# A change to a kernel

A Trainium2 kernel in raw Bass. Each change is traced through the code before it is run; then its result is given, and at the end why.

## The inputs

From the reference program:

~~~python
D_MODEL = 2048
BATCH = 1
SEQ = 256
DEPTH = 1
CTX_LEN = 256
GRID_W = 64
N_MIXERS = 3
MIXER_NA = 0
MIXER_GMLP = 1
MIXER_CONV = 2
NA_HEADS = 16
HEAD_DIM = D_MODEL // NA_HEADS
WIN_H = 8
WIN_W = 16
QROWS = 2
GM_WIDTH = 2 * D_MODEL
GM_GROUPS = 16
GM_GROUP_DIM = GM_WIDTH // GM_GROUPS
GM_CHUNK = 128
FFN_DIM = 5504
N_MOD = 6
EPS = 1e-6
H_A = 8
DQK_A = 128
DV_A = 256
D_A = H_A * DV_A
QK_A = H_A * DQK_A
CHUNK = 64
CONV_K = 4
H_B = 16
D_NOPE = 128
D_ROPE = 64
D_HQK = D_NOPE + D_ROPE
D_VB = 128
D_B = H_B * D_VB
Q_LORA = 512
KV_LORA = 512
Q_BLOCK = 128
ROPE_THETA = 10000.0
NEG_INF = -1e30
SPLIT_SIZES = (QK_A, QK_A, D_A, D_A, H_A, H_A, D_A, Q_LORA, KV_LORA, D_ROPE, D_B, D_MODEL, D_MODEL)
N_IN = sum(SPLIT_SIZES)
_drawn_inputs = setup_inputs
def setup_inputs(seed=0):
    out = dict(first_inputs(seed))
    for name, value in second_inputs(seed + 1).items():
        if name != "x":
            out[name + "_2"] = value
    return out
def setup_inputs(seed=0):
    import zlib
    import numpy as np
    out = dict(_drawn_inputs(seed))
    spreads = {}
    factors = {'norm_mix_g': 8.0,
     'b_ada': 2.739,
     'na_q_g': 8.0,
     'na_k_g': 8.0,
     'na_rpb': 8.0,
     'ffn_conv_b': 8.0,
     'norm_g_2': 8.0,
     'mlstm_norm_g_2': 8.0,
     'q_lat_g_2': 8.0,
     'kv_lat_g_2': 8.0,
     'q_norm_g_2': 8.0,
     'k_norm_g_2': 8.0}
    for name, (base, spread) in spreads.items():
        noise = np.random.default_rng([zlib.crc32(name.encode()), seed]).standard_normal(out[name].shape)
        drawn = base * np.exp(spread * noise) if base else spread * noise
        out[name] = __import__('jax').numpy.asarray(drawn.astype(out[name].dtype))
    for name, factor in factors.items():
        out[name] = (out[name] * factor).astype(out[name].dtype)
    return out
~~~

## The kernel

This version passes the check below. Parts that the changes do not touch are left out, as marked.

~~~python
import numpy as np
import concourse.bass as bass
import concourse.mybir as mybir
F32 = mybir.dt.float32
F32R = mybir.dt.float32r
I32 = mybir.dt.int32
ALU = mybir.AluOpType
ACT = mybir.ActivationFunctionType
AX = mybir.AxisListType.X
T = 256
D = 2048
KC = 16
KB = 1024
NEG = -1.0e30
EPS = 1e-6
ADA_W = 1024
NRAW = 5
FIRST = (156, 160, 164, 168, 186, 195, 199, 203)
NCH = 8
NSPL = 3
NB = 4
TOKENS = ("v", "v2", "mv", "sig", "silu", "out", "mix", "mixb", "wa", "wb", "lat", "qr", "qn", "kn", "wo", "down0",
          "down1", "wout")
TWO_PI = 2 * np.pi
MAGIC = 12582912.0
def turn_parts():
    parts, rem = [], TWO_PI
    for bits in (5, 17):
        parts.append(float(np.round(rem * 2.0 ** bits) / 2.0 ** bits))
        rem -= parts[-1]
    return parts + [float(np.float32(rem))]
TURN = turn_parts()
SECOND = ((("sig", 0), ("sig", 1), ("sig", 2),
# ... lines 34 to 38 left out
UP_PASS = ((0, 22, 0, 22), (22, 43, 22, 21))
class Waits:
    def __init__(self, engine):
        self.engine, self.seen = engine, {}
    def wait_ge(self, sem, val):
        if val > self.seen.get(id(sem), 0):
            self.seen[id(sem)] = val
            self.engine.wait_ge(sem, val)
class Chain:
    def __init__(self, sem):
        self.sem, self.n = sem, 0
    def up(self):
        self.n += 1
        return 1
def mat_tiles(w, segs, k0=0, nk=KC):
    width = sum(s[1] for s in segs)
    step = max(1, 1024 // width)
    return [("mat", w, k, min(step, k0 + nk - k), segs) for k in range(k0, k0 + nk, step)]
def chunk_tiles(c):
    return [("chunk", "w_ada", k, 2, [(256 * c, 256), (D + 256 * c, 256)]) for k in range(0, KC, 2)]
def ada_tiles(col):
    return [("ada", "w_ada", k, 1, [(col, ADA_W)]) for k in range(KC)]
def weave(a, b):
    out, n = [], 0
    for i, t in enumerate(a):
        out.append(t)
        while n < len(b) and n * len(a) < (i + 1) * len(b):
            out.append(b[n])
            n += 1
    return out
def products():
    out = []
    def add(name, g, w, segs, k0=0, nk=KC):
        out.append((name, g, k0, nk, mat_tiles(w, segs, k0, nk)))
# ... lines 73 to 91 left out
    for g in range(4):
        add("mqk", g, "w_in", [(256 * g, 256), (1024 + 256 * g, 256)])
        add("mv", g, "w_in", [(2048 + 512 * g, 512)])
    cols = {"sig": 4096, "silu": 6160, "out": 9296, "mix": 11344}
    parts = {"qr": ("w_uq", 192, 128, 64), "qn": ("w_uq", 192, 0, 128), "kn": ("w_ukv", 256, 0, 128),
             "v2": ("w_ukv", 256, 128, 128)}
    for name, g in SECOND:
        if name in cols:
            add(name, g, "w_in", [(cols[name] + 512 * g, 512)])
        else:
            w, per, c0, n = parts[name]
# ... lines 103 to 111 left out
class Step:
    def __init__(self, kind, n, p=-1, k=0, m=0, c=0, opens=False, closes=False, first=False, last=False):
        self.kind, self.n, self.p, self.k, self.m, self.c = kind, n, p, k, m, c
        self.opens, self.closes, self.first, self.last = opens, closes, first, last
class Program:
    def __init__(self):
# ... lines 118 to 132 left out
        plan += rest[:n_wo]
        last = [t for c in range(5 * D, 6 * D, ADA_W) for t in ada_tiles(c)]
        up = rest[n_wo:n_wo + up0]
        plan += up[:8] + weave(up[8:-8], last) + up[-8:] + rest[n_wo + up0:]
        self.plan = plan
        self.mat_at = [i for i, t in enumerate(plan) if t[0] == "mat"]
# ... lines 139 to 146 left out
        self.landed, count, before = [], [0] * slots, [None] * slots
# ... lines 148 to 182 left out
    def idle(self, name, n):
        for i in range(n):
            self.at[name, i, 0] = len(self.steps)
            self.steps.append(Step("idle", len(self.steps)))
    def early(self, c):
        for half in range(2):
            self.at["early", c, half] = len(self.steps)
            self.steps.append(Step("early", c, k=half))
    def done(self, name, g):
        p = self.of[name, g]
        return self.tile0[p] + len(self.prods[p][4])
    def put(self, where, plus, job, key, phase, uses=0):
        self.side[self.at[where] + plus].append((job, key, phase, uses))
    def count(self):
        n, u = {}, 0
        for pieces in self.side:
            for job, key, phase, uses in pieces:
                if (job, phase) not in n:
                    n[job, phase] = 0
                self.order[job, key, phase] = n[job, phase]
                n[job, phase] += 1
                if uses:
                    self.use[job, key, phase] = u
                    u += uses
def schedule():
    P = Program()
# ... lines 209 to 211 left out
    for phase in range(3):
# ... lines 213 to 217 left out
        for phase in range(3):
# ... lines 219 to 231 left out
        after = ("v", 1, 0) if g == 0 else ("q", g + 1, 0) if g < 7 else ("wo", 0, 0)
# ... lines 233 to 249 left out
            plus = ((2, 3, 4, 5, 6, 7, 15, 16, 18, 19), (20, 21, 22, 23, 24, 25, 32, 33, 34, 35))
        if g == 1:
            plus = ((21, 22, 23, 24, 25, 26, 31, 32, 33, 34), (35, 36, 37, 38, 39, 40, 45, 46, 47, 48))
        if g == 7:
            plus = ((1, 1, 2, 2, 3, 3, 5, 6, 7, 7), (8, 8, 9, 9, 10, 10, 12, 13, 13, 14))
        for hh in range(2):
            for phase, n in enumerate(plus[hh]):
                P.put(after, n, "attn", 2 * g + hh, phase, (2, 0, 0, 0, 0, 0, 2, 0, 1, 0)[phase])
    place = {}
    for s, step in enumerate(P.steps):
        if step.kind == "mat" and step.opens:
            place[step.m] = s
    ends = [i for i, t in enumerate(P.plan) if t[0] == "ada" and t[2] == KC - 1]
    for a in range(8):
        m = next(P.index[i] for i in range(ends[a], len(P.plan)) if P.plan[i][0] == "mat")
        s = P.at["wo", a - 3, 0] if a in (4, 5) else place[m - 2] + 8
        P.side[s].append(("ada_red", a, 0, 1 if a < 4 else 2))
        P.side[s + 1].append(("ada_red", a, 1, 0))
    def turned(name, g, at, plus):
        P.put(at, plus, "turned", (name, g), 0, 1)
        P.put(at, plus + 1, "turned", (name, g), 1)
    def residual(name, nxt, plus, norm):
        for g in range(4):
            at, n = ((name, g + 1, 0), plus) if g < 3 else (nxt, 0 if norm else plus)
            P.put(at, n, "res", (name, g), 0)
            if norm:
                P.put(at, n, "square", (norm, g), 0)
                if g == 2:
                    P.put(at, n + 3, "presum", norm, 0)
    def normed(z, at, nxt):
        P.put(at, 0, "warm", z, 0)
        P.put(at, 0, "norm", z, 0)
        for i in range(3):
            P.put(at, 0, "scale", (z, i), 0)
        for i, n in enumerate((-1, -1, -1, 0, 2, 4, 6, 8)):
            where, plus = (at, 0) if n < 0 else (nxt, n)
            P.put(where, plus, "turned", ("x" + z, i), 0, 2 if i == 0 else 1)
            P.put(where, plus, "turned", ("x" + z, i), 1)
            if i < 5:
                P.put(where, plus, "scale", (z, i + 3), 0)
    residual("wo", ("tail", 0, 0), 4, "f")
    P.put(("wo", 2, 8), 0, "gain", "f", 0)
    normed("f", ("tail", 0, 0), ("up", 0, 0))
    for g in range(43):
        nxt = ("down0", 0, 0) if g == 21 else ("down1", 0, 0) if g == 42 else ("up", max(g + 1, 2), 0)
        for phase, n in enumerate((0, 1, 2, 3, 4, 7, 10, 12)):
            P.put(nxt, n + 3 * (g == 1), "up_out", g, phase)
    residual("down0", ("up", 22, 0), 1, None)
    residual("down1", ("tail2", 0, 0), 0, "h")
    normed("h", ("tail2", 0, 0), ("lat", 0, 0))
    P.put(("up", 4, 14), 0, "rope", 0, 0)
    P.put(("up", 6, 14), 0, "rope", 1, 0)
    P.put(("up", 8, 14), 0, "rope", 2, 0)
    for phase, n in enumerate((0, 1, 2, 8, 9)):
        P.put(("mqk", 0, 0), n, "small", 0, phase, phase in (1, 3))
    for z, nxt in enumerate((("lat", 1, 0), ("small", 0, 0))):
        for phase, n in enumerate((0, 1, 2)):
            P.put(nxt, n, "lat", z, phase)
        for i in range(2):
            turned(f"lat{z}", i, nxt if z == 0 else ("mqk", 0, 0), 5 + i)
    for g in range(4):
        P.put(("mv", g, 0), 0, "m_conv", g, 0)
        for j in range(4):
            P.put(("mv", g, 0), 1 + j, "m_conv", g, 1 + j)
        P.put(("mv", g, 0), 6, "m_conv", g, 5)
        after = ("mqk", g + 1, 0) if g < 3 else ("sig", 0, 0)
        P.put(after, 0, "mv_out", g, 0)
        for hh in range(2):
            for phase, n in enumerate((1, 2, 3, 4, 6, 7, 9, 11)):
                uses = (2, 0, 0, 0, 2, 0, 0, 0)[phase]
                P.put(after, 16 * hh + n, "mlstm", 2 * g + hh, phase, uses)
    seq = list(SECOND)
    after = {x: seq[i + 1] for i, x in enumerate(seq[:-1])}
    after[seq[-1]] = ("mixb", 0)
    for x in seq:
        name, g = x
        nxt = (*after[x], 0)
        if name in ("sig", "silu", "out"):
            P.put(nxt, 0, "gate", x, 0)
            P.put(nxt, 1, "gate", x, 1)
        elif name == "mix":
            P.put(nxt, 0, "mix", x, 0)
        elif name == "qr":
            P.put(nxt, 0, "qr_out", g, 0)
        elif name == "v2":
            P.put(nxt, 0, "v2_out", g, 0)
        else:
            for phase, n in enumerate((0, 1, 5, 6)):
                P.put(nxt, n, name + "_out", g, phase, 3 * (phase == 2))
        if name == "kn":
            base = P.at[nxt] + 9
            for hh in range(4):
                step = 9 if g < 3 else 8
# ... lines 343 to 353 left out
    for g in range(4):
        nxt = ("wb", g + 1, 0) if g < 3 else ("wout", 0, 0)
        P.put(nxt, 0, "wb_out", g, 0)
        for i in range(2):
            turned("y", 2 * g + i, nxt, 4 + 2 * i)
        P.put(("wout", g + 1, 0) if g < 3 else ("end", 0, 0), 0, "out", g, 0)
    P.count()
    return P
SEMS = ("energy", "energy_row", "energy_sq", "rx", "early", "ada_sel", "cond", "const", "xload", "cload", "pad", "bias0", "bias1", "convw", "pos", "stored", "silu_c", "hi", "lo", "used",
# ... lines 363 to 370 left out
def build(nc, I, out):
    P = schedule()
    plan, steps = P.plan, P.steps
    base = 16512
    def at(name, shape, dt, kb):
        return nc.alloc_sbuf_tensor_at(name, shape, dt, offset=base + int(kb * KB))
    S = {n: nc.alloc_semaphore("s_" + n) for n in SEMS}
    s_raw = [nc.alloc_semaphore(f"s_raw{i}") for i in range(NRAW + len(FIRST))]
    raw = [at(f"raw{i}", [128, 1024], F32, 4 * i) for i in range(NRAW)]
    raw += [at(f"first{i}", [128, 1024], F32, kb) for i, kb in enumerate(FIRST)]
    wh = [at(f"wh{i}", [128, 1024], F32R, 20 + 4 * i) for i in range(NSPL)]
    wl = [at(f"wl{i}", [128, 1024], F32R, 32 + 4 * i) for i in range(NSPL)]
    X = at("X", [128, KC, T], F32, 44)
    XT = at("XT", [128, 2, D], F32, 44)
    ada_acc = [at(f"ada_acc{i}", [128, ADA_W], F32, 60 + 4 * i) for i in range(2)]
    CSP = at("CSP", [128, KC, 32], F32, 60)
    AR = [at(f"AR{i}", [128, 512], F32, 62 + 2 * i) for i in range(2)]
    used = [68]
    def const(name, shape, dt=F32):
        n = int(np.prod(shape[1:])) * 4
        t = at(name, shape, dt, used[0])
        used[0] += ((n + 31) // 32 * 32) / KB
        assert used[0] <= 74, (name, used[0])
        return t
# ... lines 395 to 404 left out
    MOD = const("MOD", [128, 6, KC])
    MODC = const("MODC", [128, 2, KC])
    bada = const("bada", [128, 6, KC])
    CS = const("CS", [128, 2, KC])
# ... lines 409 to 426 left out
    RQ = const("RQ", [128, 2, 8])
# ... lines 428 to 434 left out
    CV = const("CV", [128, 3, 8])
# ... lines 436 to 438 left out
    DIAG = at("DIAG", [128, 4, 128], F32, 74)
    XHL = at("XHL", [128, 2, KC, 512], F32R, 76)
    XC = at("XC", [128, KC, T], F32, 140)
    OHL = at("OHL", [128, 2, KC, T], F32R, 140)
    QB = [at(f"QB{i}", [128, 2, T], F32, 172 + 10 * i) for i in range(2)]
    KBf = [at(f"KB{i}", [128, 2, 512], F32, 174 + 10 * i) for i in range(2)]
    VB = [at(f"VB{i}", [128, 4, T], F32, 178 + 10 * i) for i in range(2)]
    SB = [at(f"SB{i}", [128, 512], F32, 192 + 2 * i) for i in range(2)]
    BH = [at(f"BH{i}", [128, 6, 64], F32, 196 + 1.5 * i) for i in range(2)]
    PT = at("PT", [128, 4, T], F32, 199)
    SQ = [at(f"SQ{i}", [128, 512], F32, 203 + 2 * i) for i in range(2)]
    RX = at("RX", [128, 512], F32, 190)
    RV = [at(f"RV{i}", [128, 512], F32, 180 + 2 * i) for i in range(2)]
    ESQ = [at(f"ESQ{i}", [128, 512], F32, 164 + 2 * i) for i in range(4)]
    NT = [at(f"NT{i}", [128, 4, T], F32, 172 + 4 * i) for i in range(2)]
    MT = [at(f"MT{i}", [128, T], F32, 180 + i) for i in range(6)]
    padt = at("padt", [120, 2, 128], F32, 192)
    rpbt = at("rpbt", [120, 2, 31], F32, 194)
    GATE = {"wo": at("G1", [128, D], F32, 108), "down0": at("G2", [128, D], F32, 192)}
    GATE["down1"] = GATE["down0"]
    RTMP = at("RTMP", [128, 2, 512], F32, 182)
    HN = {"f": at("HNF", [128, 2, D], F32, 124), "h": at("HNH", [128, 2, D], F32, 166)}
    MTF = [at(f"MTF{i}", [128, 2, T], F32, 186 + 2 * i) for i in range(2)]
    FHL = at("FHL", [128, KC, 2, T], F32R, 76)
    HID = at("HID", [128, 2, 22, T], F32R, 108)
    fcw = at("fcw", [128, 86, 3], F32, 152)
    fcb = at("fcb", [128, 86], F32, 153.25)
    CA = [at(f"CA{i}", [128, 2, T], F32, 154 + 2 * i) for i in range(2)]
    UP = [at(f"UP{i}", [128, 2, T], F32, 158 + 2 * i) for i in range(2)]
    CE = [at(f"CE{i}", [128, T], F32, 162 + i) for i in range(2)]
    HHL = at("HHL", [128, 2, KC, T], F32R, 76)
    LAT = at("LAT", [128, 2, 2, 4, T], F32R, 108)
    HA = at("HA", [128, 2, D], F32, 124)
    OB = at("OB", [128, 2, D], F32, 140)
    MQK = [at(f"MQK{i}", [128, 4, T], F32, 156 + 4 * i) for i in range(2)]
    MV = [at(f"MV{i}", [128, 2, 2, T + 1], F32, 164 + 5 * i) for i in range(2)]
    LQN = [at(f"LQN{i}", [128, 4, T], F32, 156 + 16 * i) for i in range(2)]
    LKN = [at(f"LKN{i}", [128, 4, T], F32, 160 + 16 * i) for i in range(2)]
    LV = [at(f"LV{i}", [128, 2, 512], F32, 164 + 16 * i) for i in range(2)]
    LQR = [[at(f"LQR{i}{n}", [128, 2, T], F32, kb) for n, kb in enumerate(kbs)] for i, kbs in enumerate(((168, 74), (184, 205)))]
    LKR = [at(f"LKR{i}", [128, 2, T], F32, 170 + 16 * i) for i in range(2)]
    LTMP = at("LTMP", [128, 2, 512], F32, 174)
    LJUNK = at("LJUNK", [128, 2, 512], F32, 192)
    MA = at("MA", [128, 2, 128], F32, 185)
    ME = at("ME", [128, 384], F32, 186)
    MP = at("MP", [128, 384], F32, 188)
    MSQ = at("MSQ", [128, 2, T], F32, 189.5)
    LS = at("LS", [128, 3, 128], F32, 188)
    LP = at("LP", [128, 3, 128], F32, 189.5)
    QKT = at("QKT", [128, 2, 4, 128], F32, 191)
    QRT = at("QRT", [128, 2, 4, 64], F32, 195)
    QRR = at("QRR", [128, 2, 4, 64], F32, 197)
    RT = at("RT", [128, 2, 4, 64], F32, 199)
    KRH = at("KRH", [128, 2, 4, 64], F32, 201)
    RA, RB = (at(f"R{n}", [128, 2, 2, 64], F32, 203 + i) for i, n in enumerate("AB"))
    KRR, KR1, KR2, KROT = (at(f"KR{n}", [128, 2, 64], F32, kb) for n, kb in zip("R12T", (205, 205.5, 206, 207)))
    KRF = at("KRF", [64, T], F32, 186)
# ... lines 496 to 498 left out
    CSN = [at(f"CSN{i}", [128, 2, 32], F32, 188.5 + i / 2) for i in range(2)]
    GROW = at("GROW", [128, T], F32, 196)
    RG = [at(f"RG{i}", [128, 2, 512], F32, 60 + 4 * i) for i in range(2)]
    VHL = at("VHL", [128, 2, KC, T], F32R, 156)
    WHL = at("WHL", [128, 2, KC, T], F32R, 76)
    GA = at("GA", [128, 2, D], F32, 108)
    GB = at("GB", [128, 2, D], F32, 124)
    PG = [nc.alloc_psum_tensor(f"PG{i}", [128, 2, 512], F32) for i in range(2)]
    PS = [nc.alloc_psum_tensor(f"PS{i}", [128, 512], F32) for i in range(NB)]
    PX = PS[3]
    pad_dram = nc.dram_tensor("pad_rpb", [16 * 15 * 128 + 256], F32)
    def xready(z, k):
        u = use("turned", ("x" + z, k // 2), 0)
        return emptied(u + k) if k < 2 else emptied(u)
    def bank(u):
        return PS[u % NB]
    def use(job, key, phase, more=0):
        return P.use[job, key, phase] + more
    def emptying(u):
        return S[f"side{u % NB}"]
    def free(u):
        return emptying(u), u // NB + (u % NB < 3)
    def full(u):
        return S["side"], u + 1
    def emptied(u):
        return emptying(u), u // NB + 1 + (u % NB < 3)
    def nth(job, key, phase):
        return P.order[job, key, phase] + 1
    def turn(name, g):
        return g if name == "k" and g < 2 else P.of[name, g] + 1
    def out_sem(name, g):
        if name == "q" and g < 2:
            return S[f"side{g + 1}"]
        return S[f"out{turn(name, g) % 2}"]
    def out_done(name, g):
        return out_sem(name, g), turn(name, g) // 2 + 1
    def result(name, g):
        return PG[turn(name, g) % 2]
    def q_result(g):
        return PS[g + 1][:, :] if g < 2 else result("q", g)[:, 0, :]
    def product_done(name, g):
        if name in ("q", "k") and g < 2:
            n = (("k", 0), ("k", 1), ("q", 0), ("q", 1)).index((name, g))
            return (S["early"], n + 1) if n < 3 else (S["used"], KC)
        return S["used"], P.done(name, g)
    def q_squares(g):
        return ESQ[g] if g < 2 else SQ[0]
    def k_squares(g, j):
        return ESQ[2 + j] if g == 1 else SQ[j]
    def mod_done(z, c):
        return S["mod_lo"], nth("mod", (z, c), 1)
    def gate_cols(name, g):
        return GATE[name][:, 512 * g:512 * g + 512]
    def gate_done(name, g):
        return emptied(use("ada_red", (4 if name == "wo" else 6) + g // 2, 0, g % 2))
    spreads = sorted((u, x) for x, u in P.use.items()
                     if (x[0], x[2]) == ("k_mul", 0))
    def diag_nth(job, key):
        job = {"k": "k_mul"}.get(job, job)
        return [x[:2] for _, x in spreads].index((job, key)) + 1
    def flat(a):
        return a.rearrange("p a n -> p (a n)")
    def quad(a):
        return a.rearrange("p (a c) n -> p a (c n)", a=2)
    def two(a):
        return a.rearrange("p (a n) -> p a n", a=2)
    def cols4(a, g):
        return a[:, :, 512 * g:512 * g + 512]
    turns = {"lat0": (LTMP, LAT[:, 0, :, :, :], "lat0", glat[:, 0, :]), "lat1": (LTMP, LAT[:, 1, :, :, :], "lat1", glat[:, 1, :]),
             "ha": (HA, VHL, "ha", mg), "ob": (OB, WHL, "ob", None), "y": (GA, VHL, "y", None),
             "xf": (HN["f"], FHL[:, :, :, :].rearrange("p k a t -> p a k t"), "f", A1[:, 0, :]), "xh": (HN["h"], HHL, "h", g2)}
    def rev(tile, off, dims):
        return bass.AP(tile, off + 63, dims + [[-1, 64]])
    def raw_of(i):
        t = plan[i]
        return raw[P.slot[i]][:, 0:t[3] * sum(s[1] for s in t[4])]
    def weights(step):
        t = P.prods[step.p][4][step.m - P.tile0[step.p]]
        n = sum(s[1] for s in t[4])
        m = step.m % NSPL
        return (x[m][:, step.c * n:step.c * n + n] for x in (wh, wl))
    def norm_source(z, j):
        return (XC if z == "c" else X)[:, 4 * j:4 * j + 4, :]
    def rx(z):
        return RX[:, T:2 * T] if z == "c" else RX[:, 0:T]
    def mod_to(z, c):
        o = T * (z == "c")
        return XHL[:, 0, c, o:o + T], XHL[:, 1, c, o:o + T]
    def shift(z, c):
        return (MOD if z == "x" else MODC)[:, 0, c:c + 1]
# ... lines 589 to 593 left out
    def sync(sp):
# ... lines 595 to 597 left out
        for i, (kind, name, k, nk, segs) in enumerate(plan):
            j = P.slot_before[i]
            if j is not None:
                n = P.index[j]
                if plan[j][0] == "mat":
                    w.wait_ge(S["lo"], n + 1)
                elif plan[j][0] == "chunk":
                    w.wait_ge(S["ada_pe"], n + 1)
# ... lines 606 to 620 left out
    def gpsimd(po):
# ... lines 622 to 624 left out
        for dst, src in consts:
            po.dma_start(dst[tuple(slice(None) for _ in dst.shape)], I[src]).then_inc(S["const"], 16)
        po.memset(padt[:, :, :], 0.0).then_inc(S["pool"], 1)
        w.wait_ge(S["pool"], 3)
# ... lines 629 to 678 left out
    def tensor(pe):
        w = Waits(pe)
        def chunk(n):
# ... lines 682 to 689 left out
            for kk in range(2):
                k = 2 * t + kk
                p0 = 32 * (k % 4)
                end = pe.matmul(PX[p0:p0 + 32, :], CSP[:, k, :], src[:, 512 * kk:512 * kk + 512], start=k < 4,
                                stop=k >= KC - 4, skip_group_check=True)
            end.then_inc(S["ada_pe"], 1)
        def early(c, half):
            w.wait_ge(S["lo"], 2 * c + 2)
            if c == 0:
                w.wait_ge(S["rx"], 1)
            k0, k1 = 2 * c, 2 * c + 1
            order = [(j, (k0,)) for j in range(4)] + [(j, (k1,)) for j in range(4)] + [(j, (k0, k1)) for j in range(4, 8)]
            for n in range(4) if half == 0 else range(4, 12):
                j, ks = order[n]
                for k in ks:
                    w.wait_ge(S["lo"], k + 1)
                    w.wait_ge(*mod_done("x", k))
                    w.wait_ge(*mod_done("c", k))
                    hi, lo = wh[k % NSPL], wl[k % NSPL]
                    t = 512 if j < 4 else T
                    dst = PG[j // 2][:, j % 2, :] if j < 4 else PS[j // 2 - 1][:, T * (j % 2):T * (j % 2) + T]
                    cols = slice(128 * j, 128 * j + 128)
                    pe.matmul(dst, hi[:, cols], XHL[:, 0, k, 0:t], start=k == 0 and (j < 4 or j % 2 == 0), stop=False,
                              skip_group_check=True)
                    pe.matmul(dst, hi[:, cols], XHL[:, 1, k, 0:t], start=False, stop=False, skip_group_check=True)
                    end = pe.matmul(dst, lo[:, cols], XHL[:, 0, k, 0:t], start=False, stop=k == KC - 1,
                                    skip_group_check=True)
                if c == NCH - 1 and n in (5, 7, 9):
                    end.then_inc(S["early"], 1)
            if half:
                end.then_inc(S["used"], 2)
        def operands(name, k):
            if name in ("q", "k", "v"):
                w.wait_ge(*mod_done("x", k))
                if name != "q":
                    w.wait_ge(*mod_done("c", k))
                n = T if name == "q" else 2 * T
                return XHL[:, 0, k, 0:n], XHL[:, 1, k, 0:n]
            if name == "wo":
                w.wait_ge(*emptied(use("attn", k, 8)))
                return OHL[:, 0, k, :], OHL[:, 1, k, :]
            if name == "up":
                w.wait_ge(*xready("f", k))
                return FHL[:, k, 0, :], FHL[:, k, 1, :]
            if name in ("down0", "down1"):
                w.wait_ge(S["h_lo"], k + 22 * (name == "down1") + 1)
                return HID[:, 0, k, :], HID[:, 1, k, :]
            if name in ("qr", "qn", "v", "kn", "v2"):
                z = name in ("v2", "kn")
                w.wait_ge(*emptied(use("turned", (f"lat{int(z)}", k // 2), 0)))
                return LAT[:, int(z), 0, k, :], LAT[:, int(z), 1, k, :]
            if name == "wa":
                w.wait_ge(*emptied(use("turned", ("ha", k // 2), 0)))
                return VHL[:, 0, k, :], VHL[:, 1, k, :]
            if name == "wb":
                w.wait_ge(*emptied(use("turned", ("ob", k // 2), 0)))
                return WHL[:, 0, k, :], WHL[:, 1, k, :]
            if name == "wout":
                w.wait_ge(*emptied(use("turned", ("y", k // 2), 0)))
                return VHL[:, 0, k, :], VHL[:, 1, k, :]
            w.wait_ge(*xready("h", k))
            return HHL[:, 0, k, :], HHL[:, 1, k, :]
        def product(step):
            name, g, k0, nk, tiles = P.prods[step.p]
            t = turn(name, g)
            ps = PG[t % 2]
            if step.opens:
                w.wait_ge(S["lo"], step.m + 1)
            if step.first:
                w.wait_ge(S[f"out{t % 2}"], t // 2)
                if (name, g) == ("up", 0):
                    w.wait_ge(S[f"out{(t + 1) % 2}"], (t + 1) // 2)
            xh, xl = operands(name, step.k)
            hi, lo = weights(step)
            if name == "up":
                for j in range(hi.shape[1] // 128):
                    cols = slice(128 * j, 128 * j + 128)
                    dst = PG[(t + j % 2) % 2][:, j // 2, :] if g == 0 else ps[:, j, :]
                    pe.matmul(dst, hi[:, cols], flat(FHL[:, step.k, :, :]), start=step.first, stop=False, skip_group_check=True)
                    end = pe.matmul(dst[:, 0:T], lo[:, cols], xh, start=False, stop=step.last, skip_group_check=True)
            elif name in TOKENS:
                n = hi.shape[1]
                per = 512 // n
                for j in range(xh.shape[1] // 128):
                    dst, cols = ps[:, j // per, n * (j % per):n * (j % per) + n], slice(128 * j, 128 * j + 128)
                    pe.matmul(dst, xh[:, cols], hi, start=step.first and j % per == 0, stop=False, skip_group_check=True)
                    pe.matmul(dst, xl[:, cols], hi, start=False, stop=False, skip_group_check=True)
                    end = pe.matmul(dst, xh[:, cols], lo, start=False, stop=step.last, skip_group_check=True)
            else:
                n = xh.shape[1]
                per = 512 // n
                for j in range((hi.shape[1] + 127) // 128):
                    c0, c1 = 128 * j, min(128 * j + 128, hi.shape[1])
                    dst = ps[0:c1 - c0, j // per, n * (j % per):n * (j % per) + n]
                    pe.matmul(dst, hi[:, c0:c1], xh, start=step.first and j % per == 0, stop=False, skip_group_check=True)
                    pe.matmul(dst, hi[:, c0:c1], xl, start=False, stop=False, skip_group_check=True)
                    end = pe.matmul(dst, lo[:, c0:c1], xh, start=False, stop=step.last, skip_group_check=True)
            if step.closes:
                end.then_inc(S["used"], 1)
        def spread(u, n):
            w.wait_ge(*free(u))
            pe.matmul(bank(u)[:, 0:128 * n], ones[:, :], flat(DIAG[:, 0:n, :]), start=True, stop=True).then_inc(S["side"], 1)
        def piece(job, key, phase):
            u = P.use.get((job, key, phase), 0)
            ps = bank(u)
            if (job, phase) == ("energy", 1):
                z, j = key
                w.wait_ge(S["pool"], 2)
                w.wait_ge(S["energy_sq"], nth("energy", key, 0))
                for ch in range(4):
                    o = T * (z == "c")
                    end = pe.matmul(PS[0][32 * ch:32 * ch + 32, o:o + T], ones[:, 0:32], NT[j % 2][:, ch, :],
                                    start=z == "x" and j == 0, stop=j == 3, skip_group_check=True)
                end.then_inc(S["energy"], 1)
            elif (job, phase) == ("rx", 1):
                w.wait_ge(S["energy_row"], 1)
                pe.matmul(PS[1][:, :], ones[:, :], AR[1][:, :], start=True, stop=True).then_inc(S["energy"], 1)
            elif (job, phase) == ("rows", 1):
                w.wait_ge(*const_done)
                w.wait_ge(S["ada_row"], key + 1)
                w.wait_ge(S["energy_row"], 1)
                if key:
                    w.wait_ge(S["gain"], key)
                for b in range(4):
                    end = pe.matmul(PS[0][:, 2 * b:2 * b + 2], AR[key % 2][:, 128 * b:128 * b + 128], sel[:, :],
                                    start=b == 0, stop=b == 3, skip_group_check=True)
                end.then_inc(S["ada_sel"], 1)
            elif (job, phase) == ("ada_red", 0):
# ... lines 818 to 825 left out
                for b in range(8):
                    end = pe.matmul(ps[:, b:b + 1], ada_acc[key % 2][:, 128 * b:128 * b + 128], ones[:, 0:1],
                                    start=b == 0, stop=b == 7, skip_group_check=True)
                end.then_inc(S["side"], 1)
            elif (job, phase) == ("q_out", 1):
                w.wait_ge(S["q_sq"], key + 1)
                w.wait_ge(*free(u))
                for n in range(4):
                    end = pe.matmul(ps[:, n:n + 1], q_squares(key)[:, 128 * n:128 * n + 128], m128, start=n == 0, stop=n == 3,
                                    skip_group_check=True)
                end.then_inc(S["side"], 1)
            elif (job, phase) == ("k_sum", 0):
# ... lines 838 to 840 left out
                for n in range(4):
                    end = pe.matmul(ps[:, n:n + 1], k_squares(g, j)[:, 128 * n:128 * n + 128], m128, start=n == 0, stop=n == 3,
                                    skip_group_check=True)
                end.then_inc(S["side"], 1)
            elif (job, phase) == ("k_mul", 0):
                w.wait_ge(S["diag"], diag_nth("k", key))
                spread(u, 4)
            elif job == "warm":
                p = P.of["up" if key == "f" else "lat", 0]
                t = p + 1
                m = P.tile0[p]
                w.wait_ge(S["lo"], m + 1)
                w.wait_ge(S[f"out{t % 2}"], t // 2)
                for n in range(28):
                    pe.matmul(PG[t % 2][:, 0, :], wh[m % NSPL][:, 0:128], wh[m % NSPL][:, 0:512], start=True, stop=True)
            elif job == "attn":
                h, g = key, key // 2
# ... lines 858 to 873 left out
                elif phase == 8:
# ... lines 875 to 878 left out
                    for kc in range(4):
                        end = pe.matmul(ps[:, 0:256], VB[b][:, kc, 128 * hh:128 * hh + 128], PT[:, kc, :], start=kc == 0,
                                        stop=kc == 3)
                    end.then_inc(S["side"], 1)
            elif (job, phase) == ("small", 1):
                w.wait_ge(S["kr_raw"], 1)
                w.wait_ge(*free(u))
                for n in range(2):
                    end = pe.transpose(ps[:, 64 * n:64 * n + 64], KRF[:, 128 * n:128 * n + 128], ident[0:64, 0:64])
                end.then_inc(S["side"], 1)
            elif (job, phase) == ("small", 3):
                w.wait_ge(S["gate_d"], 1)
                w.wait_ge(*free(u))
                for n, (row, c) in enumerate(((0, 0), (0, 128), (4, 0), (4, 128))):
                    end = pe.transpose(ps[:, 8 * n:8 * n + 8], gates[:, row, c:c + 128], ident[0:8, 0:8])
                end.then_inc(S["side"], 1)
            elif job == "mlstm":
                h, g = key, key // 2
                hh, b = h % 2, g % 2
                if phase == 0:
                    w.wait_ge(*emptied(use("small", 0, 3)))
                    w.wait_ge(S["gate_d"], 1)
                    w.wait_ge(*free(u))
                    pe.matmul(ps[:, 0:T], ident[:, h:h + 1].to_broadcast([128, 128]), GROW[:, :], start=True,
                              stop=True).then_inc(S["side"], 1)
                    q, k = MQK[b][:, hh, :], MQK[b][:, 2 + hh, :]
                    w.wait_ge(S["m_qk"], g + 1)
                    w.wait_ge(*free(u + 1))
                    pe.matmul(bank(u + 1)[:, 0:256], k[:, 0:128], q, start=True, stop=False, skip_group_check=True)
                    pe.matmul(bank(u + 1)[:, 256:384], k[:, 128:256], q[:, 128:256], start=False, stop=True,
                              skip_group_check=True).then_inc(S["side"], 1)
                elif phase == 4:
                    w.wait_ge(*emptied(use("mlstm", h, 0, 1)))
                    w.wait_ge(*out_done("mv", g))
                    w.wait_ge(S["mv_ones"], 2)
                    w.wait_ge(*free(u))
                    pe.matmul(ps[:, 0:T + 1], MP[:, 0:128], MV[b][:, 0, hh, :], start=True,
                              stop=True).then_inc(S["side"], 1)
                    w.wait_ge(*free(u + 1))
                    pe.matmul(bank(u + 1)[:, 0:T + 1], MP[:, 128:256], MV[b][:, 0, hh, :], start=True, stop=False)
                    pe.matmul(bank(u + 1)[:, 0:T + 1], MP[:, 256:384], MV[b][:, 1, hh, :], start=False,
                              stop=True).then_inc(S["side"], 1)
            elif (job, phase) == ("turned", 0):
# ... lines 922 to 927 left out
                elif name == "ob":
                    w.wait_ge(S["gated"], P.order["gate", ("out", i // 2), 1] + 1)
                elif name in ("xf", "xh"):
                    for n in range(2):
                        w.wait_ge(S[f"scaled{n}"], nth("scale", (name[1], i), 0))
                else:
                    w.wait_ge(S["y"], 2 * (i // 2) + 2)
                w.wait_ge(*free(u))
                apart = name in ("xf", "xh") and i == 0
                for ch in range(2):
                    if apart and ch:
# ... lines 939 to 963 left out
            elif job == "mla":
                h, g = key, key // 4
                hh, b = h % 4, g % 2
                if phase == 0:
# ... lines 968 to 972 left out
                    qr, kr = LQR[b][hh % 2][:, hh // 2, :], LKR[b][:, hh // 2, :]
                    pe.matmul(ps[:, 0:256], qn[:, 128:256], kn, start=True, stop=False, skip_group_check=True)
                    pe.matmul(ps[:, 0:256], qr[:, 128:256], kr, start=False, stop=False, skip_group_check=True)
                    pe.matmul(ps[:, 256:384], qn[:, 0:128], kn[:, 0:128], start=False, stop=False, skip_group_check=True)
                    pe.matmul(ps[:, 256:384], qr[:, 0:128], kr[:, 0:128], start=False, stop=True,
                              skip_group_check=True).then_inc(S["side"], 1)
                elif phase == 5:
                    w.wait_ge(S["l_exp"], h + 1)
                    w.wait_ge(*free(u))
                    for n, blk in enumerate((2, 0, 1)):
                        end = pe.transpose(ps[:, 128 * n:128 * n + 128], LS[:, blk, :], ident[:, :])
                    end.then_inc(S["side"], 1)
                elif phase == 7:
# ... lines 986 to 988 left out
                    v = LV[b][:, :, 128 * hh:128 * hh + 128]
                    pe.matmul(ps[:, 0:128], LP[:, 0, :], v[:, 0, :], start=True, stop=False, skip_group_check=True)
                    pe.matmul(ps[:, 128:256], LP[:, 1, :], v[:, 0, :], start=False, stop=False, skip_group_check=True)
                    pe.matmul(ps[:, 128:256], LP[:, 2, :], v[:, 1, :], start=False, stop=True,
                              skip_group_check=True).then_inc(S["side"], 1)
        for s, step in enumerate(steps):
            if step.kind == "chunk":
# ... lines 996 to 1002 left out
    def scalar(ac):
# ... lines 1004 to 1006 left out
        def split_upto(m):
            while front[0] < len(P.mat_at) and front[0] <= m:
                n = front[0]
                i = P.mat_at[n]
                src = raw_of(i)
                w.wait_ge(s_raw[P.slot[i]], P.landed[i])
                if n >= NSPL:
                    w.wait_ge(S["used"], n - NSPL + 1)
                ac.activation(wh[n % NSPL][:, 0:src.shape[1]], src, ACT.Copy).then_inc(S["hi"], 1)
                front[0] += 1
        def piece(job, key, phase):
# ... lines 1018 to 1053 left out
            elif (job, phase) == ("q_out", 0):
# ... lines 1055 to 1057 left out
                w.wait_ge(*product_done("q", g))
                ps = q_result(g).rearrange("p (a n) -> p a n", n=64)
                ac.activation(rev(q_squares(g), 0, [[512, 128], [64, 8]]), ps, ACT.Square).then_inc(S["q_sq"], 1)
                if g >= 2:
                    w.wait_ge(*full(use("attn", 2 * g - 3, 0, 1)))
                w.wait_ge(S["scales"], 3)
                ac.activation(rev(QB[b], 0, [[512, 128], [64, 8]]), ps, ACT.Copy,
                              scale=gqk[:, 0:1]).then_inc(out_sem("q", g), 1)
            elif (job, phase) == ("k_out", 0):
# ... lines 1067 to 1084 left out
            elif job == "attn":
# ... lines 1086 to 1105 left out
                if phase == 9:
                    u = use("attn", h, 8)
                    w.wait_ge(*full(u))
                    ac.activation(OHL[:, 0, h, :], bank(u)[:, 0:256], ACT.Copy).then_inc(S["o_hi"], 1)
            elif (job, phase) == ("up_out", 0):
                g, b = key, key % 2
                if g >= 2:
                    w.wait_ge(S["conv"], g - 1)
                w.wait_ge(*product_done("up", g))
                ac.activation(UP[b][:, :, :], result("up", g)[:, :, 0:T], ACT.Copy).then_inc(S["u_hi"], 1)
            elif (job, phase) == ("up_out", 2):
                g, b = key, key % 2
                if g == 0:
# ... lines 1119 to 1126 left out
                end.then_inc(S["centre"], 1)
            elif (job, phase) == ("up_out", 5):
                g, b = key, key % 2
                if g >= 2:
                    w.wait_ge(S["h_lo"], g - 1)
                w.wait_ge(S["conv"], g + 1)
                ac.activation(CE[b][:, :], CA[b][:, 0, :], ACT.Silu).then_inc(S["gated_f"], 1)
            elif (job, phase) == ("up_out", 6):
                g, b = key, key % 2
                if g >= 22:
# ... lines 1137 to 1260 left out
            elif (job, phase) in (("qn_out", 3), ("kn_out", 3)):
# ... lines 1262 to 1272 left out
                else:
                    w.wait_ge(S["kr_rot"], 1)
                    for n in range(2):
                        rows = slice(64 * n, 64 * n + 64)
                        end = ac.activation(LQR[b][n][rows, :, :], two(bank(u + 2)[rows, :]), ACT.Copy)
                    end.then_inc(emptying(u + 2), 1)
# ... lines 1279 to 1284 left out
            elif job == "mla":
                h, g = key, key // 4
                hh, b = h % 4, g % 2
                LSf = flat(LS[:, :, :])
                if phase == 1:
                    u = use("mla", h, 0)
# ... lines 1291 to 1297 left out
                elif phase == 6:
                    u = use("mla", h, 5)
                    w.wait_ge(*full(u))
                    if h >= 1:
                        w.wait_ge(*full(use("mla", h - 1, 7)))
                    ac.activation(flat(LP[:, :, :]), bank(u)[:, 0:384], ACT.Copy).then_inc(emptying(u), 1)
                elif phase == 8:
                    u = use("mla", h, 7)
# ... lines 1306 to 1312 left out
            elif (job, phase) == ("turned", 1):
# ... lines 1314 to 1321 left out
                w.wait_ge(*full(u))
                if name in ("xf", "xh") and i == 0:
                    if name == "xf":
                        w.wait_ge(S["gain"], NCH + 1)
# ... lines 1326 to 1331 left out
                elif name == "xf":
                    if i >= 2:
                        w.wait_ge(*emptied(use("turned", ("xf", i - 2), 0, int(i == 2))))
                    for n, to in enumerate((dst[:, 0, 2 * i, :], dst[:, 0, 2 * i + 1, :], MTF[i % 2][:, 0, :])):
                        k = 2 * i + n % 2
                        end = ac.activation(to, bank(u)[:, T * (n % 2):T * (n % 2) + T], ACT.Identity,
                                            scale=gain[:, k:k + 1], bias=MOD[:, 3, k:k + 1])
                elif gain is None:
# ... lines 1340 to 1350 left out
        for s, step in enumerate(steps):
# ... lines 1352 to 1355 left out
    def vector(dv):
# ... lines 1357 to 1376 left out
        def split_upto(m):
            while front[0] < len(plan) and (plan[front[0]][0] != "mat" or P.index[front[0]] <= m):
                i = front[0]
                n = P.index[i]
                if plan[i][0] == "ada":
                    ada(n)
                elif plan[i][0] == "mat":
                    src = raw_of(i)
                    x = src.shape[1]
                    w.wait_ge(S["hi"], n + 1)
                    dv.tensor_tensor(wl[n % NSPL][:, 0:x], src, wh[n % NSPL][:, 0:x], ALU.subtract).then_inc(S["lo"], 1)
                front[0] += 1
        def rsqrt(src, n, eps, sem=None, mean=1, to=None):
            v, y, a = CV[:, 0, 0:n], CV[:, 1, 0:n], CV[:, 2, 0:n]
            w.wait_ge(S["diag"], written[0])
# ... lines 1392 to 1405 left out
            for i in range(3):
# ... lines 1407 to 1411 left out
                w.wait_ge(c.sem, c.n)
                if i == 2 and to is not None:
                    dv.scalar_tensor_tensor(out=to[0], in0=a, scalar=1.5, in1=y, op0=ALU.add,
                                            op1=ALU.mult).then_inc(to[1], 1)
                    w.wait_ge(*to[1:])
                    return to[0]
                dv.scalar_tensor_tensor(out=y, in0=a, scalar=1.5, in1=y, op0=ALU.add,
                                        op1=ALU.mult).then_inc(c.sem, c.up())
            w.wait_ge(c.sem, c.n)
            return y
        def diag(job, key, cols, n):
            d = written[0]
            assert diag_nth(job, key) == d + 1, (job, key)
            if d:
                w.wait_ge(*full(spreads[d - 1][0]))
            w.wait_ge(*const_done)
            dv.tensor_tensor(DIAG[:, 0:n, :], ident[:, :].unsqueeze(1).to_broadcast([128, n, 128]),
                             cols.unsqueeze(2).to_broadcast([128, n, 128]), ALU.mult).then_inc(S["diag"], 1)
            written[0] += 1
        def piece(job, key, phase):
# ... lines 1432 to 1456 left out
            elif (job, phase) == ("rows", 2):
                f = slice(2 * key, 2 * key + 2)
                w.wait_ge(*const_done)
                w.wait_ge(S["ada_sel"], key + 1)
# ... lines 1461 to 1492 left out
            elif job == "norm":
# ... lines 1494 to 1496 left out
                dv.scalar_tensor_tensor(out=xss[:, :], in0=xsq[:, :, 3], scalar=1.0 / D, in1=xss[:, :], op0=ALU.mult,
                                        op1=ALU.add).then_inc(c.sem, c.up())
                rsqrt(xss[:, :], 2, 0.0, to=(xr[:, :], S["xr"], n))
            elif job == "presum":
                w.wait_ge(S["xsq"], 4 * P.order["norm", key, 0] + 3)
# ... lines 1502 to 1520 left out
            elif (job, phase) == ("mod", 1):
                z, ch = key
                n = P.order[job, key, 1]
                w.wait_ge(S["mod_hi"], n + 1)
                hi, lo = mod_to(z, ch)
                dv.scalar_tensor_tensor(out=lo, in0=MT[n % 6][:, :], scalar=shift(z, ch), in1=hi, op0=ALU.add,
                                        op1=ALU.subtract).then_inc(S["mod_lo"], 1)
            elif (job, phase) == ("q_out", 2):
# ... lines 1529 to 1545 left out
            elif job == "attn":
                h, g = key, key // 2
                hh, b = h % 2, g % 2
                for t in range(2):
                    if phase == 1:
# ... lines 1551 to 1556 left out
                        dv.scalar_tensor_tensor(
                            out=SB[t][:, 0:256], in0=bank(u)[:, 0:256], scalar=RQ[:, b, 2 * hh + t:2 * hh + t + 1],
                            in1=flat(BH[h % 2][:, 2 - 2 * t:6 - 2 * t, :]), op0=ALU.mult,
                            op1=ALU.add).then_inc(S["biased"], 1)
                    elif phase == 3:
# ... lines 1562 to 1578 left out
            elif job == "res":
# ... lines 1580 to 1589 left out
                for j in range(2):
                    w.wait_ge(*((c.sem, c.n) if j == 0 else out_done(name, g)))
                    dv.tensor_tensor(x[:, j, :], RTMP[:, j, :], x[:, j, :], ALU.add).then_inc(S["res"], 1)
            elif (job, phase) == ("up_out", 1):
                g, b = key, key % 2
                w.wait_ge(S["u_hi"], g + 1)
                dv.tensor_tensor(UP[b][:, :, :], result("up", g)[:, :, T:2 * T], UP[b][:, :, :],
                                 ALU.add).then_inc(out_sem("up", g), 1)
            elif job == "up_out" and phase in (3, 4):
                g, b, z = key, key % 2, phase - 3
                ch, u, dst = g + 43 * z, UP[b][:, z, :], CA[b][:, z, :]
# ... lines 1601 to 1607 left out
                if z == 1:
                    end.then_inc(S["conv"], 1)
            elif (job, phase) == ("up_out", 7):
                g, b = key, key % 2
                w.wait_ge(S["h_hi"], g + 1)
                dv.tensor_tensor(HID[:, 1, g % 22, :], CE[b][:, :], HID[:, 0, g % 22, :], ALU.subtract).then_inc(S["h_lo"], 1)
            elif (job, phase) == ("rope", 0):
# ... lines 1615 to 1639 left out
                w.wait_ge(c.sem, c.n)
                ang_, whole_, t_ = (flat(x[:, :, :]) for x in (ang, whole, turn_))
                dv.tensor_scalar(t_, ang_, 1.0 / TWO_PI, step, ALU.mult, ALU.add).then_inc(c.sem, c.up())
                w.wait_ge(c.sem, c.n)
# ... lines 1644 to 1656 left out
            elif (job, phase) == ("small", 0):
                ps = result("small", 0)
                dv.tensor_scalar(gates[:, 0, :], ps[64:72, 0, 0:T], gb[:, 0:1], None, ALU.add)
                w.wait_ge(S["kr_raw"], 1)
                dv.tensor_scalar(gates[:, 1, :], ps[96:104, 0, 0:T], gb[:, 1:2], None,
                                 ALU.add).then_inc(out_sem("small", 0), 1)
            elif (job, phase) == ("small", 2):
# ... lines 1664 to 1670 left out
                G = gates
# ... lines 1672 to 1691 left out
            elif (job, phase) == ("small", 4):
                u = use("small", 0, 3)
                w.wait_ge(*full(u))
                dv.tensor_copy(flat(aT[:, :, :]), bank(u)[:, 0:16])
                dv.tensor_copy(flat(eT[:, :, :]), bank(u)[:, 16:32]).then_inc(emptying(u), 1)
            elif (job, phase) == ("lat", 1):
                w.wait_ge(S["lat_sq"], key + 1)
# ... lines 1699 to 1795 left out
            elif job == "mla":
                h, g = key, key // 4
                hh, b = h % 4, g % 2
                LSf = flat(LS[:, :, :])
                if phase == 1:
                    u = use("mla", h, 0)
# ... lines 1802 to 1820 left out
            elif (job, phase) == ("turned", 1):
                (name, i), u = key, use("turned", key, 0)
                _, dst, _, gain = turns[name]
                if name in ("xf", "xh") and i == 0:
                    for k in range(2):
                        w.wait_ge(*((S["xlo"], 1 if name == "xf" else 2) if k == 0 else (S[name + "_hi"], 1)))
# ... lines 1827 to 1891 left out
        for s, step in enumerate(steps):
# ... lines 1893 to 1902 left out
def constants():
    c = {"ident": np.eye(128)}
    c["means"] = np.tile(1.0 / np.array([2048, 512, 256, 192, 128, 192, 192]), (128, 1))
# ... lines 1906 to 1917 left out
    c["freq"] = np.tile(f, (128, 1))
    return {n: np.ascontiguousarray(v, np.float32) for n, v in c.items()}
def kernel(**inputs):
    import concourse.bacc as _bacc
    from concourse.bass_utils import run_bass_kernel_spmd as _run
    a = {k: np.asarray(v) for k, v in inputs.items()}
    def cols(v, n):
        return v.reshape(n, 128).T
    arr = {
# ... lines 1927 to 1939 left out
        "g_rope": np.tile(np.stack([a["q_norm_g_2"][0, 128:], a["k_norm_g_2"][0, 128:]]), (128, 1, 1)),
# ... lines 1941 to 1949 left out
    for name, v in arr.items():
        v = np.ascontiguousarray(v)
        arrays[f"in_{name}"] = v
        aps[name] = nc.dram_tensor(f"in_{name}", v.shape, mybir.dt.from_np(v.dtype), kind="ExternalInput").ap()
    out = nc.dram_tensor("out_x", [T, D], F32, kind="ExternalOutput").ap()
# ... lines 1955 to 1958 left out
~~~

## The check

Each version is built for the chip and then run in the instruction-level simulator with its race detector on. The run must end, and the outputs must be finite and agree with the reference within bounds. A version can fail by a data race, a semaphore race, a deadlock, NaN or inf, wrong values, a read of memory that it has not written, or a refusal by the build. The simulator fills memory that was never written with NaN and refuses most reads of bytes that still belong to an earlier tile.

## Change 1, to the kernel above

~~~diff
--- before.py
+++ after.py
@@ -292,8 +292,9 @@
     normed("f", ("tail", 0, 0), ("up", 0, 0))
     for g in range(43):
         nxt = ("down0", 0, 0) if g == 21 else ("down1", 0, 0) if g == 42 else ("up", max(g + 1, 2), 0)
-        for phase, n in enumerate((0, 1, 2, 3, 4, 7, 10, 12)):
-            P.put(nxt, n + 3 * (g == 1), "up_out", g, phase)
+        P.put(("up", g if g > 1 else 0, KC - 1), 0, "up_out", g, 1)
+        for phase, n in ((2, 0), (3, 1), (4, 2), (5, 8), (6, 12), (7, 14)):
+            P.put(nxt, n + (g == 1), "up_out", g, phase)
     residual("down0", ("up", 22, 0), 1, None)
     residual("down1", ("tail2", 0, 0), 0, "h")
     normed("h", ("tail2", 0, 0), ("lat", 0, 0))
@@ -762,11 +763,13 @@
             xh, xl = operands(name, step.k)
             hi, lo = weights(step)
             if name == "up":
-                for j in range(hi.shape[1] // 128):
-                    cols = slice(128 * j, 128 * j + 128)
-                    dst = PG[(t + j % 2) % 2][:, j // 2, :] if g == 0 else ps[:, j, :]
-                    pe.matmul(dst, hi[:, cols], flat(FHL[:, step.k, :, :]), start=step.first, stop=False, skip_group_check=True)
-                    end = pe.matmul(dst[:, 0:T], lo[:, cols], xh, start=False, stop=step.last, skip_group_check=True)
+                dst = [PG[(t + j % 2) % 2][:, j // 2, :] if g == 0 else ps[:, j, :] for j in range(hi.shape[1] // 128)]
+                for j, to in enumerate(dst):
+                    pe.matmul(to, hi[:, 128 * j:128 * j + 128], flat(FHL[:, step.k, :, :]), start=step.first, stop=False,
+                              skip_group_check=True)
+                for j, to in enumerate(dst):
+                    end = pe.matmul(to[:, 0:T], lo[:, 128 * j:128 * j + 128], xh, start=False, stop=step.last,
+                                    skip_group_check=True)
             elif name in TOKENS:
                 n = hi.shape[1]
                 per = 512 // n
~~~

### Trace

1. The hunks in the diff's order.
- Hunk 1, in `schedule`. The loop that put `up_out` phases 0 to 7 at `nxt` is gone. Phase 1 now goes at `("up", g if g > 1 else 0, KC - 1)`, plus 0. Phases 2 to 7 go at `nxt` with offsets 0, 1, 2, 8, 12, 14, plus 1 when g is 1. It touches `P.side`, `P.order`, and through them the buffers `UP`, `CA`, `CE`, `HID`, the banks of `PG`, and the semaphores `u_hi`, `out0`, `out1`, `centre`, `conv`, `gated_f`, `h_hi`, `h_lo`.
- Hunk 2, in `product` of the tensor queue, branch `name == "up"`. The matmuls of one k step are regrouped: all `hi` products over the list `dst`, then all `lo` products. It touches the `PG` banks and the variable `end`.

2. Hunk 2, shapes. For g = 0 the tile is 512 wide, since `dst` uses both halves of both `PG` tensors: j = 0, 1, 2, 3 gives `PG[t%2][:,0]`, `PG[(t+1)%2][:,0]`, `PG[t%2][:,1]`, `PG[(t+1)%2][:,1]`. Each `[:, x, :]` is 512 fp32, one 2 KiB bank. For a later g the width is 256 and j = 0, 1 gives `ps[:,0,:]` and `ps[:,1,:]`. The output of a `hi` matmul is 512 columns and of a `lo` matmul `to[:, 0:T]`, 256 columns. These equal the old ones.

3. Hunk 2, accumulation. Could the new order clear a partial sum? `start=step.first` is on the `hi` matmul only, once per bank at k = 0. The PSUM page of the Trainium skill says a starting matmul clears the written bits of its own 2 KiB bank and no other. At k = 0 each of the four banks is started once, and its `lo` matmul follows later, finds the bit set and adds. At k = 7 and k = 15 nothing starts and all add. No bank is started after its `lo` has been added, so the sums are unchanged.

4. Hunk 2, completion. `end` is the last `lo` matmul, and `if step.closes: end.then_inc(S["used"], 1)` hangs on it. The Trainium skill's TensorE page states that matmuls complete in program order, so all `hi` and `lo` reads of the tile have ended when `used` rises. This closes.

5. Hunk 1, the phases listed by hand. Old: `enumerate((0, 1, 2, 3, 4, 7, 10, 12))` gave phases 0, 1, 2, 3, 4, 5, 6, 7. New: the separate put gives phase 1, and the tuple gives 2, 3, 4, 5, 6, 7. Phase 0 occurs in neither. For g = 0 the entries are 1 at `("up", 0, 15)` and 2 to 7 at `("up", 2, 0)`. For g = 1 phase 1 is also at `("up", 0, 15)` and the rest at `("up", 2, 0)` plus 1. For g = 21, `nxt` is `("down0", 0, 0)`; for g = 42 it is `("down1", 0, 0)`. No g gets phase 0.

6. What did phase 0 do? In `scalar`, the branch `(job, phase) == ("up_out", 0)` waits `w.wait_ge(S["conv"], g - 1)` for g >= 2, then `product_done("up", g)`, and runs `ac.activation(UP[b][:, :, :], result("up", g)[:, :, 0:T], ACT.Copy).then_inc(S["u_hi"], 1)`. Three things went with it: the write of `UP[b]`, the increment of `u_hi`, and the waits on `conv` and on the product. The branch itself is still in the code but is reached only for a piece in `P.side`.

7. Does phase 1 still need them? The vector branch is unchanged by the diff: `w.wait_ge(S["u_hi"], g + 1)`, then `dv.tensor_tensor(UP[b][:, :, :], result("up", g)[:, :, T:2 * T], UP[b][:, :, :], ALU.add).then_inc(out_sem("up", g), 1)`. It reads `UP[b]` as its second input and waits for `u_hi`. For g = 0 the wait is `u_hi >= 1`; for g = 1, 2; for g = 20, 21; for g = 42, 43.

8. Is there another increment of `u_hi`? The only printed `then_inc(S["u_hi"], 1)` is in scalar phase 0. No other printed `P.put` carries the job `up_out` with phase 0. The lines left out of the scalar and vector functions are untouched by the diff. Since the passing thresholds count one increment per g, 43 in all, from the printed phase 0 alone, a second source would exceed the count that `g + 1` expects. The value therefore stays 0, and the vector queue stops at its first `up_out` piece, g = 0, on step `("up", 0, 15)`.

9. What follows on the other queues? `out_sem("up", 0)` is raised only after that wait, so the tensor queue meets `w.wait_ge(S[f"out{t % 2}"], t // 2)` in a later `up` product that reuses the same `PG` tensor and stops. The vector queue also makes `lo` in `split_upto`, so weight tiles run out too. Nothing releases the vector engine.

10. Could a data error be met before the stop? The missing `conv` wait would matter for g >= 2 only, and the unwritten `UP[b]` is read only behind the `u_hi` wait. Neither access is issued. Scalar phase 2, which increments `centre`, has its waits left out, so what it reads first is not established here. Nothing printed lets it raise `u_hi`.

11. Could the builder's Python fail first? `("up", 0, KC - 1)` is a valid key, since `nk` is 16 for `up` at g = 0 and `("up", 4, 14)` is used already. `up_out` pieces carry uses = 0, so `P.use` and the bank rotation of `side` stay as before. The printed `up_out` branches take their counts from g, not from `P.order`, so a missing phase 0 raises no lookup there.

12. Weighing. The regrouped matmuls keep bank order and completion. The schedule drops the only producer of `u_hi` while its consumer still waits for `g + 1`. This is met on every schedule, at g = 0, before any effect of the lost waits. The forecast is a hang: the vector queue waits forever on `u_hi >= 1`.

Verdict before the run: it deadlocks (chance of passing: 3 in 100).

### Result

The version deadlocked.

~~~text
DeadlockException: Deadlock detected!
simulate(): machine quiescent with 59 timeline(s) still parked — deadlock:
  core 0 I-15790: parked on SemWait { wait: SyncWait { sync_type: semaphore, id: 128, ant_name: Some("s_out0"), wait_mode: sem_ge_imm, wait_value: Some(14), wait_reg: None }, receive_overhead_ns: 8 }
  core 0 I-20514: parked on SemWait { wait: SyncWait { sync_type: semaphore, id: 162, ant_name: Some("s_u_hi"), wait_mode: sem_ge_imm, wait_value: Some(1), wait_reg: None }, receive_overhead_ns: 7 }
  core 0 I-23708: parked on SemWait { wait: SyncWait { sync_type: semaphore, id: 160, ant_name: Some("s_gated_f"), wait_mode: sem_ge_imm, wait_value: Some(1), wait_reg: None }, receive_overhead_ns: 35 }
[cut]
~~~

## Trying a fix

Steps 5 to 8 found it: `s_u_hi` parked at 1 is phase 1 of g = 0. `s_out0` at 14 and `s_gated_f` at 1 are likely downstream; the message is cut. Phase 0 must return before phase 1, at the same step, keeping the early placement.

~~~diff
--- before.py
+++ after.py
@@ -293,5 +293,6 @@
     for g in range(43):
         nxt = ("down0", 0, 0) if g == 21 else ("down1", 0, 0) if g == 42 else ("up", max(g + 1, 2), 0)
-        P.put(("up", g if g > 1 else 0, KC - 1), 0, "up_out", g, 1)
+        for phase in range(2):
+            P.put(("up", g if g > 1 else 0, KC - 1), 0, "up_out", g, phase)
         for phase, n in ((2, 0), (3, 1), (4, 2), (5, 8), (6, 12), (7, 14)):
             P.put(nxt, n + (g == 1), "up_out", g, phase)
~~~

Each g again raises `u_hi` once, after the waits on `conv` and the product, so all 43 thresholds are met. The last weight tile opens at k = 12, or k = 14 for g = 0, so its splits likely precede the waits at k = 15. `conv` of g - 2 comes from `("up", g - 1, 2)`, earlier on the vector queue. Left-out waits of phases 2 to 6 under the new offsets are the remaining risk. Chance of passing: 85 in 100.

The patched version passed the check.

The run confirms that `u_hi` lacked its producer and that the early placement holds in the simulator; the patched version was not run on a chip. The patch cures the fault and gives up no part of the change. That splits precede the waits rested on left-out lines. The forecast's "`conv` of g - 2 comes from `("up", g - 1, 2)`" fails for g = 2, 3 and 23: `("up", 2, 2)`, `("up", 2, 3)` and `("down0", 0, 2)`, still earlier. Its "after the waits on `conv` and the product" holds from g = 2; g = 0 and g = 1 wait for the product alone. Hunk 2 was not tested alone.

## Why change 1 failed

A wait for at least a count passes only if enough increments are issued; the code's `w.wait_ge(S["u_hi"], g + 1)` needs one from phase 0 for each g. Before the change, `enumerate` over eight offsets numbered the phases itself, so each got a place. A chip would hang too (not run): the Trainium skill's hang guide lists unsatisfiable semaphore waits as a cause.

The trace in hindsight. The forecast of a deadlock was right, and by the real cause. Steps 5 to 8 decided it. Step 9's stop on an `out` semaphore fits the message, which does not name the engine. Step 8 rested in part on left-out lines, by the argument that a second source would exceed the count. That alone proves little, since a wait for at least a count also passes when more increments come. The message settles it: a wait parked at 1 shows that nothing had raised `u_hi`, and the run of the patched version, which restores only phase 0, agrees with it. Step 10 left open what scalar phase 2 reads, and the printed part of the message reports no data error. The regrouped matmuls of steps 2 to 4 stand in the patched version, which passed the check.

To carry over. When a change rewrites the list that schedules a job's phases, list the old and new phase numbers side by side, and for each one missing find its semaphore increment and every wait that still counts on it.
